# A change to a kernel

A Trainium2 kernel in Tile. Each change is traced through the code before it is run; then its result is given, and at the end why.

## The inputs

From the reference program:

~~~python
D_MODEL = 1024
BATCH = 1
SEQ = 512
DEPTH = 1
D_MIX = D_MODEL
HEAD_DIM = 64
ATTN_HEADS = (D_MIX // 2) // HEAD_DIM
ATTN_DIM = ATTN_HEADS * HEAD_DIM
CONV_DIM = D_MIX - ATTN_DIM
CONV_K = 3
IDX_HEADS = 8
IDX_DIM = 64
IDX_SCALE = (IDX_DIM ** -0.5) * (IDX_HEADS ** -0.5)
TOPK_KEYS_MAX = 256
QUERY_BLOCK = 128
ROPE_THETA = 500000.0
ROPE_DIM = HEAD_DIM // 4
N_EXPERTS = 64
TOP_K_EXPERTS = 8
EXPERT_DIM = 256
SHARED_DIM = 256
ROUTED_SCALE = 2.5
DISPATCH_BLOCK = 128
EPS = 1e-6
IN_SPLITS = (CONV_DIM, CONV_DIM, CONV_DIM, ATTN_DIM, ATTN_DIM, ATTN_DIM,
             IDX_HEADS * IDX_DIM, IDX_DIM, IDX_HEADS)
IN_COLS = sum(IN_SPLITS)
DEPTH_2 = 2
CHUNK = 64
Q_BLOCK = 128
N_MIXERS = 2
N_A = (DEPTH_2 + 1) // 2
N_B = DEPTH_2 // 2
MLA_HEADS = 8
MLA_NOPE = 128
MLA_ROPE = 64
MLA_V = 128
MLA_Q_RANK = 384
MLA_KV_RANK = 256
MLA_IN = MLA_Q_RANK + MLA_KV_RANK + MLA_ROPE
ROPE_THETA_2 = 10000.0
DIFF_HEADS = 8
DIFF_HEAD_DIM = 64
DIFF_V = 2 * DIFF_HEAD_DIM
def setup_inputs(seed=0):
    out = dict(first_inputs(seed))
    for name, value in second_inputs(seed + 1).items():
        if name != "x":
            out[name + "_2"] = value
    return out
def setup_inputs(seed=0):
    import zlib
    import numpy as np
    out = dict(_drawn_inputs(seed))
    spreads = {}
    factors = {'q_norm_g': 8.0,
     'k_norm_g': 8.0,
     'kidx_norm_g': 5.12,
     'mla_g_q_2': 8.0,
     'mla_g_kv_2': 8.0,
     'diff_lam_k1_2': 2.908,
     'diff_lam_q2_2': 56.472,
     'diff_lam_k2_2': 200.0,
     'diff_g_sub_2': 70.75}
    for name, (base, spread) in spreads.items():
        noise = np.random.default_rng([zlib.crc32(name.encode()), seed]).standard_normal(out[name].shape)
        drawn = base * np.exp(spread * noise) if base else spread * noise
        out[name] = __import__('jax').numpy.asarray(drawn.astype(out[name].dtype))
    for name, factor in factors.items():
        out[name] = (out[name] * factor).astype(out[name].dtype)
    return out
~~~

## The kernel

This version passes the check below. Parts that the changes do not touch are left out, as marked.

~~~python
import math
from contextlib import ExitStack, contextmanager
import numpy as np
import concourse.bass as bass
import concourse.tile as tile
from concourse import mybir
from concourse.bass import IndirectOffsetOnAxis
from concourse._compat import with_exitstack
F32 = mybir.dt.float32
F32R = mybir.dt.float32r
BF16 = mybir.dt.bfloat16
I32 = mybir.dt.int32
AF = mybir.ActivationFunctionType
OP = mybir.AluOpType
AX = mybir.AxisListType
PSUM = bass.MemoryType.PSUM
DRAM = bass.MemoryType.DRAM
S = 512
D = 1024
NT = 4
HEADS = 8
NE = 64
CAP = 128
DFF = 2816
ALPHA = 4.0 ** 0.25
LAMBDA_INIT = 0.8 - 0.6 * math.exp(-0.3)
NEG = -1e30
SLOTS = 22
FIX, PAIRS = 2, 16
CAPS = ((2, 128), (5, 192), (16, 128), (24, 96), (32, 80), (50, 64), (64, 48))
LR=8; LA=2; MOE_RAW=7
MORE=(5,6)
# ... lines 33 to 39 stand in the diff
CONV_FIRST, FILL = 20, 1.2
def _consts():
    c = {}
    c["ident"] = np.eye(128, dtype=np.float32)
    half = 8
    inv = (np.float32(500000.0) ** (-np.arange(half, dtype=np.float32) / np.float32(half))).astype(np.float32)
    c["invf"] = np.ascontiguousarray(np.broadcast_to(inv, (128, half)))
    invm = (np.float32(10000.0) ** (-np.arange(0, 64, 2, dtype=np.float32) / np.float32(64))).astype(np.float32)
    ang = (np.arange(S, dtype=np.float32)[:, None] * invm[None, :]).astype(np.float32).astype(np.float64)
    cos = np.cos(ang).astype(np.float32)
    sin = np.sin(ang).astype(np.float32)
    tab = np.concatenate([cos, cos, -sin, sin], axis=1)
    c["rope_m"] = np.ascontiguousarray(tab.reshape(NT, 128, 128).transpose(1, 0, 2))
    q = np.arange(128)[:, None]
    j = np.arange(512)[None, :] - 384
    dist = -np.abs(q - j).astype(np.float32)
    chunk = (j // 64) <= (q // 64)
    c["alibi"] = np.where(chunk, dist, np.float32(NEG)).astype(np.float32)
    c["cmask"] = np.where(chunk[:, 384:], np.float32(0), np.float32(NEG)).astype(np.float32)
    c["causal"] = np.where(j[:, 384:] <= q, np.float32(0), np.float32(NEG)).astype(np.float32)
    return c
class _Stream:
    def __init__(self, k, jobs, raw=4, ahead=1):
        self.k, self.jobs = k, jobs
        self.raw, self.ahead = raw, ahead
        self.nd = self.ns = self.ng = 0
        self.rawt, self.hl = {}, {}
        self.order = False
    def _load(self):
        ap = self.jobs[self.nd][0]
        if callable(ap):
            ap = ap()
        t = self.k.slot(F32, "wraw")
        if isinstance(ap, list):
            n, vs = 0, []
            for x in ap:
                v, n = self._part(t, n, x)
                vs.append(v)
            self.rawt[self.nd] = (t, n, vs)
        else:
            v, n = self._part(t, 0, ap)
            self.rawt[self.nd] = (t, n, v)
        self.nd += 1
    def _part(self, t, o, ap):
        shp = list(ap.shape)
        n = 1
        for s in shp[1:]:
            n *= s
        v = t[:shp[0], o:o + n]
        if len(shp) == 3:
            v = v.rearrange("p (a b) -> p a b", b=shp[2])
        elif len(shp) == 4:
            v = v.rearrange("p (a b c) -> p a b c", b=shp[2], c=shp[3])
        if len(shp) == 4:
            for i in range(shp[1]):
                self.k.nc.sync.dma_start(out=v[:, i], in_=ap[:, i])
        else:
            self.k.nc.sync.dma_start(out=v, in_=ap)
        return v, o + n
    def _split(self):
        i = self.ns
        kind = self.jobs[i][1]
        if kind:
            t, n, v = self.rawt.pop(i)
            H, L = self.k.slot(F32R, "wh"), self.k.slot(F32R, "wl")
            self.k.split(H[:, :n], L[:, :n], t[:, :n])
            self.hl[i] = (H, L, n, v)
        self.ns += 1
    def pump(self, freed):
        while self.nd < len(self.jobs) and self.nd < freed + self.raw:
            if callable(self.jobs[self.nd][0]) and not self.order:
                break
            self._load()
    def more(self):
        if self.ns < len(self.jobs):
            if self.ns not in self.rawt:
                self.pump(self.ns)
            self._split()
            self.pump(self.ns)
    def get(self, joint=False):
# ... lines 120 to 156 left out
class _K:
# ... lines 158 to 170 left out
    def slot(self, dt=F32, name="s", shape=None):
        t = self.heap.tile([128, 2048], dt, name=name, tag="h")
        return t
    def ps(self):
        return self.psum.tile([128, 512], F32, name="b", tag="b")
    def sm(self, shape, name, dt=F32, bufs=None):
        return self.small.tile(shape, dt, name=name, bufs=bufs)
# ... lines 178 to 183 left out
    def split(self, H, L, x, scale=None):
        nc = self.nc
        if scale is None:
            nc.scalar.activation(H, x, AF.Copy)
            nc.vector.tensor_tensor(out=L, in0=x, in1=H.bitcast(F32), op=OP.subtract)
        else:
            nc.scalar.activation(H, x, AF.Copy, scale=scale)
            nc.vector.scalar_tensor_tensor(L, x, scale, H.bitcast(F32), op0=OP.mult, op1=OP.subtract)
# ... lines 192 to 198 left out
    def rsqrt(self, v, n, scale, eps, name):
        V = self.nc.vector
        t = self.sm([128, n], "rs_t")
        V.tensor_scalar(t, v, scale, eps, OP.mult, OP.add)
# ... lines 203 to 227 left out
    def trs(self, H, L, srcs, scale=None):
# ... lines 229 to 236 left out
        self.split(H, L, v, scale)
# ... lines 238 to 242 left out
    def proj(self, hT, nk, tiles, n=512, hook=None, w=None):
        ps = [self.ps() for _ in range(NT)]
        for kc0 in tiles:
# ... lines 246 to 248 left out
            for kk in range(wH.shape[1]):
                kc = kc0 + kk
                xH, xL = hT(kc)
                for tt in range(NT):
                    q = slice(tt * 128, tt * 128 + 128)
                    self.mm3(ps[tt][:, :n], (xH[:, q], xL[:, q]), (wH[:, kk], wL[:, kk]), kc == 0, kc == nk - 1)
# ... lines 255 to 271 left out
    def part(self, hT, ps, tt, ws):
        q = slice(tt * 128, tt * 128 + 128)
        ks = [(kc0 + kk, w[0][:, kk], w[1][:, kk]) for kc0, w in ws for kk in range(w[0].shape[1])]
# ... lines 275 to 297 left out
    def chunks(self, name, n):
        t = {}
        def f(kc, cnt=1):
            j = kc // 4
            if j not in t:
                t[j] = [self.slot(F32R, name + x).rearrange("p (a b) -> p a b", b=512) for x in "hl"]
# ... lines 304 to 318 left out
    def tok_tiles(self, name):
        t = [self.slot(F32, name) for _ in range(2)]
# ... lines 321 to 346 left out
        V = self.nc.vector
# ... lines 348 to 351 left out
        V.tensor_tensor(out=A, in0=t[:, :, 0:16], in1=bc(cc), op=OP.mult)
        V.tensor_tensor(out=B[:, :, 0:8], in0=t[:, :, 8:16], in1=bc(ss[:, 0:8]), op=OP.mult)
        V.tensor_tensor(out=B[:, :, 8:16], in0=t[:, :, 0:8], in1=bc(ss[:, 8:16]), op=OP.mult)
        V.tensor_tensor(out=t[:, :, 0:16], in0=A, in1=B, op=OP.add)
    def rope_tables(self):
        nc, V = self.nc, self.nc.vector
# ... lines 358 to 364 left out
        V.tensor_tensor(out=ang, in0=pf[:, :, None].to_broadcast([128, NT, 8]),
                        in1=inv[:, None, :].to_broadcast([128, NT, 8]), op=OP.mult)
# ... lines 367 to 385 left out
        V.tensor_tensor(out=ra, in0=ra, in1=r, op=OP.max)
# ... lines 387 to 396 left out
    def heads_T(self, dst, ps, g=None, scale=None):
        nc, V = self.nc, self.nc.vector
# ... lines 399 to 406 left out
        def put(tt, t):
            H, L = dst(0, 4)
            q = slice(tt * 128, tt * 128 + 128)
            self.trs(H[:, :, q], L[:, :, q], [t[:, c * 128:c * 128 + 128] for c in range(4)], scale)
        for tt in range(NT):
# ... lines 412 to 418 left out
            else:
                nc.scalar.activation(t, ps[tt], AF.Copy)
# ... lines 421 to 428 left out
    def attn_block(self):
        nc, V, a, st = self.nc, self.nc.vector, self.a, self.st
        ccol = self.sm([128, 8], "ccol", bufs=1)
        nc.sync.dma_start(out=ccol, in_=a["c"][0].rearrange("(p k) -> p k", k=8))
        brow = self.slot(F32, "brow")
# ... lines 434 to 440 left out
        g1 = self.slot(F32, "g1")
# ... lines 442 to 452 left out
        junk = self.slot(F32, "junk")
# ... lines 454 to 456 left out
        ab = self.slot(F32, "ab")
        A1, B1 = ab[:, :1024], ab[:, 1024:]
        hT = self.chunks("ht", 8)
        def ada(n):
            ps = self.ps()
            nc.tensor.matmul(ps, ones[0:1, :], brow[0:1, n * 512:n * 512 + 512], start=True, stop=False)
            for j in range(2):
                w = st.get()
                for kk in range(4):
                    kc = 4 * j + kk
                    nc.tensor.matmul(ps, cb[:, kc, :], w[:, kk, :], start=False, stop=kc == 7)
            c = slice((n % 2) * 512, (n % 2) * 512 + 512)
            if n < 2:
                V.tensor_copy(B1[:, c], ps)
                for tt in range(NT):
                    V.tensor_tensor(out=X(tt)[:, c], in0=X(tt)[:, c], in1=B1[:, c], op=OP.add)
                return
            V.scalar_tensor_tensor(A1[:, c], ps, 1.0, g1[:, c], op0=OP.add, op1=OP.mult)
            for tt in range(NT):
                x = X(tt)[:, c]
                V.scalar_tensor_tensor(x, x, r1[:, tt:tt + 1], A1[:, c], op0=OP.mult, op1=OP.mult)
        def turn(n):
            for tt in range(NT):
                H, L = hT(4 * n, 4)
                q = slice(tt * 128, tt * 128 + 128)
                self.trs(H[:, :, q], L[:, :, q],
                         [X(tt)[:, (4 * n + i) * 128:(4 * n + i) * 128 + 128] for i in range(4)])
        ada(2)
        ada(0)
        gain = {}
        for n in ("q_norm_g", "k_norm_g", "kidx_norm_g"):
            gain[n] = self.const.tile([128, 64], F32, name=n)
            self.row(gain[n], a[n], 0, 64)
        wa = st.get()
        ada(3)
        turn(0)
        psq = [self.ps() for _ in range(NT)]
        def first(w, ks):
            for kc in ks:
                xH, xL = hT(kc)
                for tt in range(NT):
                    q = slice(tt * 128, tt * 128 + 128)
                    self.mm3(psq[tt], (xH[:, q], xL[:, q]), (w[0][:, kc % 4], w[1][:, kc % 4]), kc == 0, kc == 7)
        self.rope_tables()
        first(wa, (0, 1))
        ada(1)
        first(wa, (2, 3))
        turn(1)
        caus = self.const.tile([128, 128], F32, name="caus")
        nc.scalar.dma_start(out=caus, in_=a["causal"])
        gcol = {}
        for n, sc in (("q_norm_g", 0.125), ("k_norm_g", 1.0)):
            gcol[n] = self.const.tile([128, 1], F32, name="c" + n)
            for p in (0, 64):
                nc.scalar.dma_start(out=gcol[n][p:p + 64], in_=a[n][0].rearrange("(d o) -> d o", o=1))
                V.memset(gcol[n][p:p + 16], 1.0)
            V.tensor_scalar(gcol[n], gcol[n], sc, None, OP.mult)
        rows = [self.slot(F32, f"row{i}") for i in range(2)]
        self.gate1, self.B2 = rows[0][:, :1024], rows[0][:, 1024:]
        self.A2, self.gate2 = rows[1][:, :1024], rows[1][:, 1024:]
        todo = [8, 9, 6, 7, 4, 5, 10, 11]
        wait = []
        def ada_sum():
            n, t = wait.pop(0)
            ps = self.ps()
            c = slice((n % 4) * 512, (n % 4) * 512 + 512)
            nc.tensor.matmul(ps, ones, t, start=True, stop=True)
            r = rows[(n - 4) // 4][:, c]
            if n in (8, 9):
                V.scalar_tensor_tensor(r, ps, 1.0, r, op0=OP.add, op1=OP.add)
                V.tensor_tensor(out=r, in0=r, in1=self.gate2[:, (n - 8) * 512:(n - 8) * 512 + 512], op=OP.mult)
            else:
                V.tensor_tensor(out=r, in0=r, in1=ps, op=OP.add)
        fed, nf = [], [0]
        def ada_feed():
            fed.append([st.get() for _ in range(2)])
            nf[0] += 1
            if nf[0] == NR:
                self.row(self.gate2, a["norm2_g"], 0, 1024)
                self.row(self.A2, a["b_ada"], 4096, 1024)
            if nf[0] == NR + 1:
                self.row(rows[0], a["b_ada"], 2048, 2048)
            if nf[0] == NF:
                self.row(self.gate2, a["b_ada"], 5120, 1024)
            for _ in range(BU):
                next(aw)
        def ada_work():
            for i, n in enumerate(todo):
# ... lines 545 to 577 stand in the diff
        qiT = self.chunks("qit", 4)
        wb = st.get()
        ada_feed()
        for kc in range(4, 8):
            first(wb, (kc,))
            next(aw)
        self.todo.append(self.heads_T(qiT, psq))
        wH, wL = st.get()
        ada_feed()
        psk = self.ps()
        for kc in range(8):
            self.mm3(psk[:72], (wH[:, kc], wL[:, kc]), hT(kc), kc == 0, kc == 7)
            if kc % 2:
                next(aw)
        kw = self.t2k()[:72]
        nc.scalar.activation(kw, psk[:72], AF.Copy)
        kwt = self.sm([128, NT, 72], "kwt", bufs=1)
        kiT = self.slot(F32R, "kit")
        kiH, kiL = kiT[:, 0:512], kiT[:, 512:1024]
        def ki_post():
            yield
            pst = self.ps()
            for tt in range(NT):
                self.tr(pst[:, tt * 72:tt * 72 + 72], kw[:, tt * 128:tt * 128 + 128])
            V.tensor_copy(kwt, pst[:, :NT * 72].rearrange("p (t n) -> p t n", n=72))
            sq = self.t2k()[:, :256].rearrange("p (t n) -> p t n", n=64)
            nc.scalar.activation(sq, kwt[:, :, 0:64], AF.Square)
            ssk = self.sm([128, NT], "ssk", bufs=1)
            V.tensor_reduce(ssk, sq, AX.X, OP.add)
            rk = self.rsqrt(ssk, NT, 1.0 / 64, 1e-6, "rk")
            kd = self.t2k().rearrange("p (t n) -> p t n", n=128)
            for tt in range(NT):
                V.scalar_tensor_tensor(kd[:, tt, 0:64], kwt[:, tt, 0:64], rk[:, tt:tt + 1], gain["kidx_norm_g"],
                                       op0=OP.mult, op1=OP.mult)
                self.rope_p(kd[:, tt:tt + 1, 0:64], self.rc[:, tt], self.rs[:, tt])
                V.tensor_copy(kd[:, tt, 64:128], kd[:, tt, 0:64])
            yield
            yield
            self.trs(kiH.rearrange("p (a b) -> p a b", b=128), kiL.rearrange("p (a b) -> p a b", b=128),
                     [kd[:, tt] for tt in range(NT)])
            yield self
        self.todo.append(ki_post())
        bias = self.const.tile([128, 1280], F32R, name="selbias")
        boff = [0, 128, 384, 768]
        isc = float(np.float32(64 ** -0.5 * 8 ** -0.5))
        wk = self.slot(F32, "work")
        work = lambda qt: wk[:, (qt - 1) * 512:(qt - 1) * 512 + (qt + 1) * 128]
        def scores():
            for qt in (3, 2, 1):
                nk = (qt + 1) * 128
                w = work(qt)
                q = slice(qt * 128, qt * 128 + 128)
                for h in range(HEADS):
                    r0 = (h % 2) * 64
                    ps = self.ps()
                    QH, QL = qiT(h // 2)
                    self.mm3(ps[:, :nk], (QH[r0:r0 + 64, q], QL[r0:r0 + 64, q]),
                             (kiH[r0:r0 + 64, :nk], kiL[r0:r0 + 64, :nk]), True, True)
                    r = self.t2k()
                    nc.scalar.activation(r[:, :nk], ps[:, :nk], AF.Relu)
                    wi = kwt[:, qt, 64 + h:65 + h]
                    if h == 0:
                        V.tensor_scalar(w, r[:, :nk], wi, None, OP.mult)
                    else:
                        V.scalar_tensor_tensor(w, r[:, :nk], wi, w, op0=OP.mult, op1=OP.add)
                    if h % 4 == 3 and (qt > 1 or h < 7):
                        yield
                    if h == 7 and qt == 3:
                        for _ in range(TP):
                            yield
                V.tensor_scalar(w, w, isc, None, OP.mult)
                V.tensor_tensor(out=w[:, nk - 128:], in0=w[:, nk - 128:], in1=caus, op=OP.add)
        def topk():
            for _ in range(TK):
                yield
            V.tensor_copy(bias[:, 0:128], caus)
            yield from scores()
            for it in range(16):
                m8 = [self.sm([128, 8], "m8", bufs=6) for _ in range(3)]
                for qt in (3, 2, 1):
# ... lines 658 to 671 left out
        st.raw = RQ
        self.todo.insert(0, self.heads_T(qT, self.proj(hT, 8, (0, 4), hook=ada_feed), gain["q_norm_g"], gcol["q_norm_g"]))
        st.raw = RV
# ... lines 675 to 682 left out
        def conv():
            ws = []
            for c in range(4):
                w = lambda k: cw[:, k, c:c + 1]
                for i in range(3):
                    ws = ws or st.get()
                    wH, wL = ws.pop(0)
# ... lines 690 to 694 left out
                    if i == 0:
                        u, y = self.t2k(), self.t2k()
                        nc.scalar.activation(u, ps, AF.Copy)
# ... lines 698 to 711 left out
        while wait:
            ada_sum()
# ... lines 714 to 769 left out
        ws = [st.get() for _ in range(2)]
        st.more()
        self.by_tile(lambda tt: [self.part(mixa, self.ps(), tt, [(0, w)]) for w in ws], done, self.moe_begin(h2T))
# ... lines 773 to 810 left out
        nc, V = self.nc, self.nc.vector
# ... lines 812 to 814 left out
        sm = self.sm([128, 1], "sum", bufs=6)
        nc.scalar.activation(p[:, :nk], ps[:, :nk], AF.Exp, bias=nm, accum_out=sm)
        return p, sm
    def attend(self, heads, logits, value, fill=None, n=0, bufs=3, ready=None):
        V = self.nc.vector
# ... lines 820 to 830 left out
        def E(h, qt):
            if qt == 0:
                pT[h] = [self.slot(F32R, x).rearrange("p (a b) -> p a b", b=512) for x in ("pth", "ptl")]
# ... lines 834 to 905 left out
        nc, V, a, P = self.nc, self.nc.vector, self.a, self.outer
# ... lines 907 to 915 left out
        self.before = P.tile([128, 128], BF16, name="before")
# ... lines 917 to 942 left out
        nc, V = self.nc, self.nc.vector
# ... lines 944 to 952 left out
    def moe_block(self, hT, h2d, x1d):
        nc, V, a, st = self.nc, self.nc.vector, self.a, self.st
# ... lines 955 to 960 left out
        iota_b, pid, before, ident_b, ones = self.iota_b, self.pid, self.before, self.ident_b, self.ones
        rb, tie, evb, slot_row, idc = self.rb, self.tie, self.evb, self.slot_row, self.idc
        ms = self.slot(F32, "ms")
# ... lines 964 to 966 left out
        nc.scalar.activation(rt, self.head[0][2][:NE], AF.Copy)
# ... lines 968 to 1082 left out
        def route():
# ... lines 1084 to 1112 left out
            nc.scalar.activation(MT, psm[:NE], AF.Copy)
# ... lines 1114 to 1150 left out
            gT = self.slot(F32R, "gt")[:NE]
# ... lines 1152 to 1167 left out
        def shared():
# ... lines 1169 to 1173 left out
            t = self.slot(F32R, "sht")
# ... lines 1175 to 1189 left out
        def shared_down():
            wH, wL = st.get()
            sT = self.shT
            sh = self.slot(F32, "sh")
# ... lines 1194 to 1217 left out
        def xpose(x):
            t = self.slot(F32R, "xet")
# ... lines 1220 to 1226 left out
        def up(ps, xT, w, half):
            o = ps.rearrange("p (m n) -> p m n", m=2)
            for kk in range(4):
                kc = 4 * half + kk
                self.mm3(o, (xT[0][:, kc], xT[1][:, kc]), (w[0][:, :, kk], w[1][:, :, kk]), kc == 0, kc == 7)
# ... lines 1232 to 1241 left out
        def down(aT, w, gate, o, rows):
            for n in range(2):
# ... lines 1244 to 1247 left out
                if n:
                    nc.scalar.activation(o[rows, c], ps[rows], AF.Copy, scale=gate[rows])
# ... lines 1250 to 1275 left out
        def overflow():
# ... lines 1277 to 1309 left out
            tmp = self.slot(F32, "ms")[:NE].bitcast(BF16)
            oh = tmp[:, 0:NB4 * W].rearrange("p (a b) -> p a b", b=W)
            col = tmp[:, 1024:1024 + (NB4 + 2) * 128].rearrange("p (a b) -> p a b", b=128)
            V.tensor_copy(col[:, 0], cn[:, 2:3].to_broadcast([NE, 128]))
            V.tensor_copy(col[:, 1], pid[:NE].to_broadcast([NE, 128]))
            for b in range(NB4):
                V.tensor_scalar(oh[:, b], iota_b[:NE, :W], pl[:, b:b + 1], None, OP.is_equal)
                V.tensor_copy(col[:, 2 + b], base[:, b:b + 1].to_broadcast([NE, 128]))
            for i in range(3):
                for b in range(NB4):
                    nc.tensor.matmul(lst[:, i * W:i * W + W], col[:, i if i < 2 else 2 + b], oh[:, b],
# ... lines 1321 to 1330 left out
        for i, (op, u, m) in enumerate(ops):
# ... lines 1332 to 1362 left out
            else:
# ... lines 1364 to 1367 left out
                if m == 0:
                    outs[u] = []
                    for _ in nb:
                        if not half:
                            t = self.slot(F32, "eo")
# ... lines 1373 to 1381 left out
        with self.tc.For_i(0, nreg) as _:
# ... lines 1383 to 1386 left out
            for i in range(2):
                wv = self.slot(F32, f"ov_{i}")
# ... lines 1389 to 1392 left out
            wv = self.slot(F32, "ov_w2")
# ... lines 1394 to 1426 left out
            H, L = self.slot(F32R, "wh"), self.slot(F32R, "wl")
# ... lines 1428 to 1455 left out
    def ln_rows(self, g, b, l):
        t = self.slot(F32, "lnrow")
# ... lines 1458 to 1465 left out
        V = self.nc.vector
# ... lines 1467 to 1470 left out
        V.scalar_tensor_tensor(y, y, r, b, op0=OP.mult, op1=OP.add)
# ... lines 1472 to 1494 left out
        V = self.nc.vector
# ... lines 1496 to 1499 left out
    def out_proj(self, mix, X, rows, out, early):
        V = self.nc.vector
# ... lines 1502 to 1505 left out
        ws = [self.st.get() for _ in range(2)]
        self.by_tile(lambda tt: [self.part(mix, self.ps(), tt, [(4, w)]) for w in ws], done, [early] if early else ())
    def rope_f(self, t, tab):
        V = self.nc.vector
# ... lines 1510 to 1512 left out
        V.tensor_tensor(out=A[:, :, 0:32], in0=t[:, :, 32:64], in1=bc(tab[:, 64:96]), op=OP.mult)
        V.tensor_tensor(out=A[:, :, 32:64], in0=t[:, :, 0:32], in1=bc(tab[:, 96:128]), op=OP.mult)
        V.tensor_tensor(out=t, in0=t, in1=bc(tab[:, 0:64]), op=OP.mult)
        V.tensor_tensor(out=t, in0=t, in1=A, op=OP.add)
# ... lines 1517 to 1527 left out
    def mla_consts(self):
        nc, a = self.nc, self.a
        gq = self.slot(F32, "gq")
# ... lines 1531 to 1537 left out
    def mla_block(self, prep, xT, xd, out, early):
        nc, V, a, st = self.nc, self.nc.vector, self.a, self.st
# ... lines 1540 to 1543 left out
        ck = self.slot(F32R, "ck").rearrange("p (a b) -> p a b", b=512)
# ... lines 1545 to 1550 left out
        scale = 192.0 ** -0.5
# ... lines 1552 to 1597 left out
        def project(hp):
            qd, kd, vd = [self.slot(F32R, n) for n in ("qd", "kd", "vd")]
            wq, wk = st.get()
            for j in range(2):
# ... lines 1602 to 1604 left out
                self.split(qd[:, j * 512:j * 512 + 512], qd[:, 1024 + j * 512:1536 + j * 512], p, scale)
# ... lines 1606 to 1623 left out
        def rotate(tt, ps):
            t = self.t2k()
            nc.scalar.activation(t, ps, AF.Copy)
# ... lines 1627 to 1631 left out
            self.trs(H[:, :, q], L[:, :, q], [t[:, c * 128:c * 128 + 128] for c in range(4)], scale)
# ... lines 1633 to 1693 left out
    def ffn_block(self, l, X, xT, out, early):
        nc, V, a, st = self.nc, self.nc.vector, self.a, self.st
# ... lines 1696 to 1698 left out
        for half, (f0, f1) in enumerate(((0, 6), (6, 11))):
# ... lines 1700 to 1736 left out
            else:
# ... lines 1738 to 1741 left out
                ws = [(kc, st.get()) for kc in ks[:-1]]
                st.ahead = 1
                ws.append((ks[-1], st.get()))
                self.by_tile(lambda tt: [self.part(aT, self.ps(), tt, ws)], done, [early] if early else ())
# ... lines 1746 to 1751 left out
    def diff_block(self, xT, xd, out, early):
        nc, V, a, st = self.nc, self.nc.vector, self.a, self.st
        st.raw, st.ahead = 3, 1
        st.more()
        dc = self.slot(F32, "dc")
# ... lines 1757 to 1762 left out
        dr = self.slot(F32R, "dr")
# ... lines 1764 to 1775 left out
        V.tensor_tensor(out=nl, in0=lam[:, 1:2], in1=lam[:, 0:1], op=OP.subtract)
# ... lines 1777 to 1779 left out
        def project(hp):
            qd, kd, vd = [self.slot(F32R, n) for n in ("qd", "kd", "vd")]
# ... lines 1782 to 1927 left out
~~~

## The check

Each version is built for the chip and then run in the instruction-level simulator with its race detector on. The run must end, and the outputs must be finite and agree with the reference within bounds. A version can fail by a data race, a semaphore race, a deadlock, NaN or inf, wrong values, a read of memory that it has not written, or a refusal by the build. The simulator fills memory that was never written with NaN and refuses most reads of bytes that still belong to an earlier tile. Tile gives a tile its slot at its first write; tiles of one tag take their slots in the order in which the code first writes them, while other ready work may be reordered; a deadlock over slots is found when the kernel is built. The race detector takes semaphore waits and drains, with what follows from them, as order. Queue order serves between TensorE's matmuls and transposes, except in the row-tile case below; on another engine it does not order a compute instruction's write after an earlier compute instruction's read, whatever the distance. It also counts as data races, when nothing orders them, two engines on one PSUM bank and 32-partition quadrant, reads included; two matmuls from different row tiles of one tiling mode into one bank and quadrant; and two Pool instructions in which different Q7 cores both read or both write the same 16 partitions, the cores being counted from each operand's start partition. A wait on an engine's compute instruction covers its earlier compute instructions. Most reads of SBUF or PSUM bytes last written under another tensor's name are refused, padding included.

## Change 1, to the kernel above

~~~diff
--- before.py
+++ after.py
@@ -33,7 +33,6 @@
 NR=3; RQ=3; RV=2
 NF=7
 BU=1
-ADA='aaaaaaaa'
 TC=3; TY=(1, 0, 0)
 TP=4
 TK=6
@@ -545,33 +544,19 @@
                 while not fed:
                     yield
                 ws = fed.pop(0)
-                if len(wait) > 1:
-                    ada_sum()
-                t = self.sm([128, 512], "p", bufs=3)
                 col = lambda j, kk: cs[:, 4 * j + kk:4 * j + kk + 1]
-                if ADA[i] == "d":
-                    for j in range(2):
-                        for kk in range(4):
-                            x, c = ws[j][:, kk], col(j, kk)
-                            if j + kk:
-                                V.scalar_tensor_tensor(t, x, c, t, op0=OP.mult, op1=OP.add)
-                            else:
-                                V.tensor_scalar(t, x, c, None, OP.mult)
-                            if kk % 2:
-                                yield
-                else:
-                    ts = self.slot(F32, "adap")
-                    for j in range(2):
-                        for kk in range(4):
-                            x = ts[:, kk * 512:kk * 512 + 512]
-                            if ADA[i] == "p" or ADA[i] == "h" and kk % 2:
-                                nc.gpsimd.tensor_scalar(x, ws[j][:, kk], col(j, kk), None, OP.mult)
-                            else:
-                                nc.scalar.activation(x, ws[j][:, kk], AF.Copy, scale=col(j, kk))
-                            if j + kk:
-                                nc.gpsimd.tensor_tensor(out=t, in0=x if j or kk > 1 else ts[:, :512], in1=t if j or kk > 1 else x, op=OP.add)
-                            if kk % 2:
-                                yield
+                for j in (1, 0):
+                    for kk in (2, 3, 0, 1):
+                        x = ws[j][:, kk]
+                        nc.scalar.activation(x, x, AF.Copy, scale=col(j, kk))
+                        if kk % 2:
+                            yield
+                    if j and wait:
+                        ada_sum()
+                t = ws[0]
+                for x, y in ((t, ws[1]), (t[:, 0:2], t[:, 2:4]), (t[:, 0], t[:, 1])):
+                    nc.gpsimd.dma_start(out=x, in_=y, accum_op=OP.add)
+                t = t[:, 0]
                 wait.append((n, t))
             yield self
         aw = ada_work()
~~~

### Trace

1. The diff, hunk by hunk.
 - Hunk 1 deletes the constant `ADA`. `NR=3`, `NF=7` and `BU=1` stay as context.
 - Hunk 2a deletes `if len(wait) > 1: ada_sum()` at the head of a chunk, and the small-pool tile "p" (bufs=3).
 - Hunk 2b deletes the heap tile "adap" and the Pool multiply and add chain.
 - Hunk 2c scales `ws[j][:, kk]` in place on ScalarE, in the order j = 1, 0 and kk = 2, 3, 0, 1, with a yield after each odd kk.
 - Hunk 2d calls `ada_sum()` after the j = 1 half when `wait` is not empty.
 - Hunk 2e folds the eight products by three accumulating DMAs from `nc.gpsimd`, and appends `t[:, 0]` of the stream tile.

2. Removal of `ADA`. Its printed uses are the two branches in the same hunk, which are deleted with it. No undefined name is left in the printed lines.

3. In-place scaling. `ws` comes from `fed.append([st.get() for _ in range(2)])`. The older code already indexes `ws[j][:, kk]` as a 512-wide piece and `ada` indexes `w[:, kk, :]`, so each is a view [128, 4, 512] of a raw "wraw" slot [128, 2048] F32. `nc.scalar.activation(x, x, AF.Copy, scale=col(j, kk))` has input and output at the same addresses, F32 in SBUF, with a [128, 1] scale from `cs`. Each of the eight pieces is visited once per chunk, so nothing is scaled twice. The raw data was written by the stream's DMA under the same tile. This closes.

4. Accumulating DMAs. Question: are they legal, and do they order among themselves? The Trainium skill, on its DMA page, ties accumulation during DMA to the GpSimd path, and `nc.gpsimd.dma_start` is that path; all operands are F32 in SBUF.
 - Shapes: [128, 4, 512] onto the same shape, then `t[:, 0:2]` += `t[:, 2:4]`, then `t[:, 0]` += `t[:, 1]`. Source and destination are disjoint in each.
 - The same page warns that another write landing between an accumulate's read and write is lost, and that queue order does not help; the earlier DMA's semaphore must be waited on. All three name the tile of `ws[0]`, so tile tracking sees each overlap as a dependency and places the wait. The ScalarE writes before them are tracked in the same way.
 - The longest row is 2048 elements, equal to the CCE maximum on that page. This gives no fault.

5. Lifetime of the appended tile. `wait.append((n, t))` holds a "wraw" slot until the matmul in `ada_sum`. That matmul now comes during the next chunk, and the final `while wait: ada_sum()` drains the last. This lengthens the hold on heap slots. The heap pool's line and the body of `get` are not printed, so a sum cannot be formed here.

6. The moved `ada_sum`. It takes `n, t = wait.pop(0)` and, for n = 8 or 9, runs `V.scalar_tensor_tensor(r, ps, 1.0, r, op0=OP.add, op1=OP.add)` with `r = rows[(n - 4) // 4][:, c]`. For n = 8 the index is 1 and c is 0:512, so r is `self.A2[:, 0:512]`. It then multiplies by `self.gate2[:, 0:512]`. Question: who writes those bytes before this read? The writer is in `ada_feed`: `if nf[0] == NR:` loads `self.gate2` from `norm2_g` and `self.A2` from `b_ada`. With NR = 3, that is the third feed. `rows` comes from `self.slot(F32, f"row{i}")` shortly before, with no printed write in between.

7. The old generator counted by hand. `todo` starts 8, 9, 6.
 - Chunk 0 runs on feed 1 and appends n = 8.
 - Chunk 1 starts on feed 2 with `len(wait)` = 1, so there is no sum, and it appends n = 9.
 - Chunk 2 leaves `while not fed` only once feed 3 has appended. `ada_feed` issues its rows before its `next(aw)`, so nf = 3 and A2 and gate2 are loaded. `len(wait)` = 2, and n = 8 is summed. NR = 3 matches that schedule exactly.

8. The new generator counted by hand from `aw = ada_work()`.
 - Feed 1 (nf = 1), next 1: i = 0, j = 1, kk = 2, 3, yield.
 - The loop `for kc in range(4, 8)` gives four nexts. Next 2: kk = 0, 1, yield. Next 3: `wait` is empty so no sum; j = 0, kk = 2, 3, yield. Next 4: kk = 0, 1, yield. Next 5: the DMAs, append of n = 8, then `while not fed: yield`.
 - Feed 2 (nf = 2, no row load because 2 is not 3), next 6: i = 1, j = 1, kk = 2, 3, yield.
 - The `psk` loop gives a next at kc = 1, 3, 5, 7. Next 7 (kc = 1): kk = 0, 1, yield. Next 8 (kc = 3): the inner loop ends, j = 1 and `wait` holds n = 8, so `ada_sum()` runs with nf = 2.

9. Can anything have loaded the rows by then? The lines from `ada_feed` through the `psk` loop are all printed once the diff is joined to the listing, and only two `ada_feed()` calls lie there. The third comes from `hook=ada_feed` in the later projection. So next 8 is traced before any row DMA into `rows[1]`. The DVE instruction names r as input and output, so the tile's first write is the same instruction that first reads it. Tile cannot order it after a DMA that the program issues later, since that DMA is seen as a later write. The bytes read are either never written or still those of the slot's previous tile. The following `tensor_tensor` reads `gate2` columns 0:512, also unwritten.

10. Remaining sums. For n = 9 the call falls in chunk 2 with nf at least 3, so A2 is loaded by then. For n = 6 the call falls in chunk 3 with nf at least 4, which meets `NR + 1`. For n = 10 the call falls in chunk 7, after feed 8, past `NF`. Only n = 8 is early. Even if its read were tolerated, the load at nf = 3 would overwrite its A2 columns.

11. Weighing. The in-place scaling and the DMA fold show no fault in the printed lines; slot pressure is open but only possible. The n = 8 sum at nf = 2 is fixed by program order on every schedule, and reads `rows[1]` before its load. The forecast is a refused read of unwritten or foreign bytes.

Verdict before the run: it reads memory that it has not written, or goes out of bounds (chance of passing: 4 in 100).

### Result

The version read memory that it had not written, or went out of bounds.

~~~text
RuntimeError: Attempt to read data for sbuf tensor row1_417 (id: 77) accessed memory that's potentially conflicting with
  - x_92 (line 171, id: 12)
~~~

## Trying a fix

Step 9 found this: `row1_417` is `rows[1]`, read by the n = 8 sum at step 8's next 8, and `x_92` is an earlier tile on those bytes. The load must precede that sum; moving it to feed 2 avoids holding another stream tile in `wait`.

~~~diff
--- before.py
+++ after.py
@@ -531,5 +531,5 @@
             fed.append([st.get() for _ in range(2)])
             nf[0] += 1
-            if nf[0] == NR:
+            if nf[0] == NR - 1:
                 self.row(self.gate2, a["norm2_g"], 0, 1024)
                 self.row(self.A2, a["b_ada"], 4096, 1024)
~~~

Feed 2 now loads `A2` and `gate2` before next 8 sums n = 8. The n = 9 sum in chunk 2 comes before the `gate2` reload at feed 7, and `rows[0]` still loads at feed 4, before chunk 3 sums n = 6. The failing build already placed `row1` before feed 3, so slot order hardly moves. A hidden fault in the accumulating DMAs or in the values remains possible, but a pass is likely. Chance of passing: 83 in 100.

The patched version passed the check.

The run confirms the earlier load and, in the simulator only, the rest of change 1; the patched version was not run on a chip. It cures the fault, because the n = 8 sum now reads loaded bytes, and all of the change stays. What it gives up is slot room: `rows[1]` is filled one feed sooner, while `rows[0]` keeps its feed. The three accumulating DMAs were not tested alone.

## Why change 1 failed

The rule comes from the code and the message: for most reads of SBUF or PSUM, a tile's bytes must be written under its own name before they are read. Before the change the guard `if len(wait) > 1:` kept that order, since it held the first sum back to chunk 2, which cannot start before the third feed.

On a chip the values would be wrong, by the code: stale bytes are used, then the nf = 3 load overwrites A2 and loses n = 8's sum. Not run.

The trace in hindsight. Steps 8 and 9 decided it, and the recount agrees. Step 7's old schedule also recounts: next 10 appends n = 9, and feed 3 loads the rows before next 11 sums n = 8.

Step 5's slot doubt rested on left-out lines, and step 3's `st.get()` views on partly unseen code. The patched version keeps the in-place scaling, the three accumulating DMAs and the longer hold, and passes, which settles the first two for the simulator only; the slot doubt about the hold was settled when the kernel was built. The overwrite named in step 10 is absent there, since the load comes at feed 2.

The forecast's order for n = 9 can be counted too: next 10 appends it, feed 3 brings next 11, and with `BU=1` next 13 comes no later than feed 5, ahead of the `gate2` reload at feed 7.

To carry over. When a change moves a consumer earlier inside a generator that is stepped by hand, count the nexts against the counter that triggers the load of each row it reads, for the first item especially.
